# A change to a kernel

A Trainium2 kernel in raw Bass. Each change is traced through the code before it is run; then its result is given, and at the end why.

## The inputs

From the reference program:

~~~python
D_MODEL = 1024
BATCH = 1
SEQ = 512
DEPTH = 2
DEC_BATCH = 8
DEC_SEQ = 4
PAST_LEN = 512
PAGE_SIZE = 128
N_A_LAYERS = DEPTH // 2
N_B_LAYERS = DEPTH - N_A_LAYERS
CHUNK = 128
E_A = 2 * D_MODEL
N_GROUPS_A = 8
GROUP_A = E_A // N_GROUPS_A
N_HEADS = 16
HEAD_DIM = 64
E_B = N_HEADS * HEAD_DIM
Q_BLOCK = 128
PLE_DIM = 256
SB_BIAS_INIT = -7.0
EPS = 1e-6
kernel_name = "yoco_gmlp_stickbreaking_step"
_drawn_inputs = setup_inputs
def setup_inputs(seed: int = 0) -> dict:
    key = jax.random.key(seed)
    ks = jax.random.split(key, 24)
    f32 = jnp.float32
    n_pages = PAST_LEN // PAGE_SIZE
    n_used = DEC_BATCH * n_pages
    n_pool = n_used + n_used // 4
    nrm = lambda k, shape, s: (jax.random.normal(k, shape, f32) * s).astype(f32)
    page_table = jax.random.permutation(ks[4], n_pool)[:n_used].reshape(DEC_BATCH, n_pages).astype(jnp.int32)
    return {
        "x_prompt": nrm(ks[0], (BATCH, SEQ, D_MODEL), 1.0),
        "x_sample": nrm(ks[1], (DEC_BATCH, DEC_SEQ, D_MODEL), 1.0),
        "cache_k": nrm(ks[2], (n_pool, PAGE_SIZE, N_HEADS, HEAD_DIM), 1.0),
        "cache_v": nrm(ks[3], (n_pool, PAGE_SIZE, N_HEADS, HEAD_DIM), 1.0),
        "page_table": page_table,
        "p_prompt": nrm(ks[5], (DEPTH, BATCH, SEQ, PLE_DIM), 1.0),
        "p_sample": nrm(ks[6], (DEPTH, DEC_BATCH, DEC_SEQ, PLE_DIM), 1.0),
        "g_norm": 1.0 + nrm(ks[7], (DEPTH, D_MODEL), 0.02),
        "w_in_a": nrm(ks[8], (N_A_LAYERS, D_MODEL, 3 * E_A), D_MODEL ** -0.5),
        "ln_v_g": 1.0 + nrm(ks[9], (N_A_LAYERS, E_A), 0.02),
        "ln_v_b": nrm(ks[10], (N_A_LAYERS, E_A), 0.02),
        "w_spatial": nrm(ks[11], (N_A_LAYERS, N_GROUPS_A, CHUNK, CHUNK), CHUNK ** -0.5),
        "b_spatial": nrm(ks[12], (N_A_LAYERS, N_GROUPS_A, CHUNK), 0.02),
        "w_out_a": nrm(ks[13], (N_A_LAYERS, E_A, D_MODEL), 0.5 * E_A ** -0.5),
        "g_kv": 1.0 + nrm(ks[14], (D_MODEL,), 0.02),
        "w_kv": nrm(ks[15], (D_MODEL, 2 * E_B), D_MODEL ** -0.5),
        "w_in_b": nrm(ks[16], (N_B_LAYERS, D_MODEL, 2 * E_B), D_MODEL ** -0.5),
        "w_out_b": nrm(ks[17], (N_B_LAYERS, E_B, D_MODEL), E_B ** -0.5),
        "b_sb": SB_BIAS_INIT + nrm(ks[22], (N_B_LAYERS, N_HEADS), 0.1),
        "w_ple": nrm(ks[18], (DEPTH, PLE_DIM, D_MODEL), 0.5 * PLE_DIM ** -0.5),
        "g_ple": 1.0 + nrm(ks[19], (DEPTH, D_MODEL), 0.02),
        "w_ple_gate": nrm(ks[20], (DEPTH, D_MODEL, D_MODEL), D_MODEL ** -0.5),
        "g_final": 1.0 + nrm(ks[21], (D_MODEL,), 0.02),
    }
def setup_inputs(seed=0):
    import zlib
    import numpy as np
    out = dict(_drawn_inputs(seed))
    spreads = {}
    factors = {'cache_k': 24.12,
     'g_norm': 2.781,
     'ln_v_g': 7.79,
     'ln_v_b': 7.985,
     'b_spatial': 8.0,
     'g_kv': 8.229,
     'b_sb': 64.0,
     'g_ple': 64.0,
     'g_final': 7.525,
     'cache_v': 8.0,
     'w_in_b': 8.0,
     'w_out_b': 8.0}
    for name, (base, spread) in spreads.items():
        noise = np.random.default_rng([zlib.crc32(name.encode()), seed]).standard_normal(out[name].shape)
        drawn = base * np.exp(spread * noise) if base else spread * noise
        out[name] = __import__('jax').numpy.asarray(drawn.astype(out[name].dtype))
    for name, factor in factors.items():
        out[name] = (out[name] * factor).astype(out[name].dtype)
    return out
~~~

## The kernel

This version passes the check below. Parts that the changes do not touch are left out, as marked.

~~~python
from contextlib import ExitStack, contextmanager
import concourse.bass as bass
from concourse import mybir
F32 = mybir.dt.float32
F32R = mybir.dt.float32r
BF16 = mybir.dt.bfloat16
I32 = mybir.dt.int32
ACT = mybir.ActivationFunctionType
ALU = mybir.AluOpType
P = 128
SLOTS = 4
AHEAD = 3
# ... lines 13 to 16 left out
        self.before, self.here, self.reg, self.per = start, 0, None, 0
# ... lines 18 to 30 left out
def repeat(eng, turns, *counts):
    with eng.Fori(0, turns) as i:
        for c, per in counts:
            c.before, c.here, c.reg, c.per = c.before + c.here, 0, i, per
        yield i
        for c, per in counts:
            assert c.here == per, (c.here, per)
    for c, per in counts:
        c.before, c.here, c.reg, c.per = c.before + per * turns, 0, None, 0
def build(nc, x_prompt, x_sample, cache_k, cache_v, page_table, p_prompt, p_sample, g_norm, w_in_a, ln_v_g,
          ln_v_b, w_spatial, b_spatial, w_out_a, g_kv, w_kv, w_in_b, w_out_b, b_sb, w_ple, g_ple, w_ple_gate,
          g_final, y_prompt, y_sample, k_prompt, v_prompt, k_sample, v_sample, chunk_v_sample):
    D = g_kv.shape[0]
    TP = x_prompt.shape[1]
    NB, NQ = x_sample.shape[0], x_sample.shape[1]
    NS = NB * NQ
    T = TP + NS
    TH = T // 2
    KT = D // P
    E_A = ln_v_g.shape[1]
    NG = w_spatial.shape[1]
    NH = b_sb.shape[1]
    DH = D // NH
    NP = NH // 2
    QB = TP // P
    TT = QB + 1
# ... lines 57 to 60 left out
    HALF = E_A // D
# ... lines 62 to 64 left out
    assert TH * 2 == T and TP == QB * P and D == KT * P and E_A == HALF * D and NP == KT
    assert g_norm.shape[0] == 2 and PAGES == QB and SCALE == 0.125 and NG == HALF * 4
    w_in_a_v = w_in_a[0].rearrange("(kt p) n -> p kt n", p=P)
    w_out_a_v = w_out_a[0].rearrange("(hf kt p) n -> hf p kt n", p=P, hf=HALF)
# ... lines 69 to 80 left out
    N_AV = E_A // P
    N_UG = 2 * KT
    N_PL = KT
    END_AV = N_AV
    END_A = N_AV + HALF * (N_UG + KT)
# ... lines 86 to 89 left out
    with ExitStack() as ctx:
# ... lines 91 to 93 left out
        def size(shape):
            n = 4
            for s in shape[1:]:
                n *= s
            return n + (-n) % 32
        def place(name, shape, dt=F32, at=None):
            where = top[0] if at is None else at[0]
            t = nc.alloc_sbuf_tensor_at(name, shape, dt, offset=where)
            if at is None:
                top[0] += size(shape)
            else:
                at[0] += size(shape)
# ... lines 106 to 117 left out
        N_COL = 2 * KT + KT + 2 * KT + KT + 2 * (E_A // P)
        cols = place("cols", [P, N_COL])
        bias = place("bias", [P, NH])
# ... lines 121 to 126 left out
        ln_s = place("ln_s", [P, 4, TT])
# ... lines 128 to 136 left out
        ln_g_c = col(E_A // P)
        ln_b_c = col(E_A // P)
# ... lines 139 to 142 left out
        assert top[0] - ms_at >= size([NS, D])
        ks_nat = place("ks_nat", [NS, D], F32, [ms_at])
        sumsq = place("sumsq", [P, T])
        raw = place("raw", [P, SLOTS, KT, P])
        w_hi = place("w_hi", [P, SLOTS, KT, P], F32R)
        w_lo = place("w_lo", [P, SLOTS, KT, P], F32R)
        at_x0, at_x1 = [top[0]], [top[0] + 2 * size([P, KT, T])]
        top[0] += 4 * size([P, KT, T])
        x1_base = at_x1[0]
        x0_base = at_x0[0]
        act_hi = [place("act_hi0", [P, KT, T], F32R, at_x0), None]
        act_lo = [place("act_lo0", [P, KT, T], F32R, at_x0), None]
        act_hi[1] = place("act_hi1", [P, KT, T], F32R, at_x1)
        act_lo[1] = place("act_lo1", [P, KT, T], F32R, at_x1)
        at = [x1_base]
        vt = place("vt", [P, 2, T], F32, at)
        ws_nat = place("ws_nat", [P, NG, P], F32, at)
        params = place("params", [N_COL, P], F32, at)
        lng_bc = place("lng_bc", [NS, E_A], F32, at)
        lnb_bc = place("lnb_bc", [NS, E_A], F32, at)
        assert at[0] <= at_x1[0]
        area = top[0]
        at = [area]
        v_nat = place("v_nat", [P, TT, E_A], F32, at)
        vhat = place("vhat", [P, 2, TT, P], F32, at)
        ws_t = place("ws_t", [P, NG, P], F32, at)
        ws_ts = place("ws_ts", [NS, NG, NB, NQ], F32, at)
        row_sum = place("row_sum", [P, NG, P + NS], F32, at)
        bs_bc = place("bs_bc", [P, NG, P + NS], F32, at)
        bs_ln = place("bs_ln", [P, P + NS], F32, at)
        u_r = place("u_r", [P, T], F32, at)
        g_r = place("g_r", [P, T], F32, at)
        assert at[0] - size([P, T]) > area + size([P, TT, E_A])
        s_t = place("s_t", [P, T], F32, at)
        v_out = place("v_out", [NS, E_A], F32, at)
        ends = [at[0]]
        at = [area]
        x_nat = place("x_nat", [P, TT, D], F32, at)
        diag = place("diag", [P, TT, P], F32, at)
        assert at[0] <= area + size([P, TT, E_A])
        at = [area]
# ... lines 184 to 193 left out
        at = [area]
# ... lines 195 to 211 left out
        at_s = [max(at[0], ats[0] + size([NS, NH, NS]) + size([P, NP, QZ]) + size([P, NP, 2, NS]) +
                    3 * size([NS, NH, NS]))]
# ... lines 214 to 218 left out
        vs_nat = place("vs_nat", [NS, D], F32, at_s)
# ... lines 220 to 233 left out
        at = [x1_base]
# ... lines 235 to 238 left out
        assert at[0] <= at_x1[0]
        at = [x0_base]
        y_t = place("y_t", [P, KT, T], F32, at)
        at = [max(ends[1], area)]
# ... lines 243 to 247 left out
        zb = [ctx.enter_context(nc.psum_tensor(f"zb{n}", [P, 512], F32)) for n in range(2)]
# ... lines 249 to 252 left out
        def wait_apart(eng, semaphore, value):
            if isinstance(value, int):
# ... lines 255 to 278 left out
        acc_read = sem("acc_read")
# ... lines 280 to 288 left out
        x_lo = sem("x_lo")
# ... lines 290 to 305 left out
        vout_step = sem("vout_step")
        vout_done = sem("vout_done")
        out_done = sem("out_done")
        ks_out = sem("ks_out")
# ... lines 310 to 361 left out
        ACC_PL0 = ACC_UG + HALF * (N_UG + KT) + PKT
        ACC_B = ACC_PL0 + KT
        ACC_S = ACC_B + 4 * NP + 2
        ACC_BO = ACC_S + PKT
# ... lines 366 to 368 left out
        def tokens(t):
            return slice(t * P, (t + 1) * P) if t < QB else slice(TP, T)
        def sl(n):
            return slice(n, n + 1) if isinstance(n, int) else bass.ds(n, 1)
# ... lines 373 to 376 left out
        def bias_of(a, e):
            return bias[:, sl(a * 2 + e)]
        block = ctx.enter_context(nc.Block())
        @block.sync
        def _(sp):
# ... lines 382 to 394 left out
            for src, n in ((g_norm[0], KT), (g_norm[1], KT), (g_kv, KT), (g_ple[0], KT), (g_ple[1], KT),
                           (g_final, KT), (ln_v_g[0], E_A // P), (ln_v_b[0], E_A // P)):
                sp.dma_start(params[r:r + n, :], src.rearrange("(r c) -> r c", c=P)).then_inc(params_in, 16)
                r += n
            for k in range(SLOTS):
                load(w_in_a_v[:, :, E_A + k * P:E_A + (k + 1) * P])
            sp.dma_start(ws_nat[:, :, :], w_spatial[0].rearrange("g t s -> t g s")).then_inc(small_in, 16)
            sp.dma_start(bs_bc[:, :, 0:P], rows(b_spatial[0], P)).then_inc(small_in, 16)
            sp.dma_start(bias[:, :], rows(b_sb[0], P)).then_inc(small_in, 16)
            sp.dma_start(lng_bc[:, :], rows(ln_v_g[0], NS)).then_inc(small_in, 16)
            sp.dma_start(lnb_bc[:, :], rows(ln_v_b[0], NS)).then_inc(small_in, 16)
# ... lines 406 to 411 left out
            with repeat(sp, N_AV // SLOTS - 1, (panel, SLOTS)) as i:
                for k in range(SLOTS):
                    load(w_in_a_v[:, :, bass.ds(i * (SLOTS * P) + (E_A + (SLOTS + k) * P), P)])
# ... lines 415 to 419 left out
            for hf in range(HALF):
                with repeat(sp, N_UG // SLOTS, (panel, SLOTS)) as i:
                    for k in range(SLOTS):
                        at0 = hf * D + (k // 2) * P + (k % 2) * 2 * E_A
                        load(w_in_a_v[:, :, bass.ds(i * (2 * P) + at0, P)])
                if hf == HALF - 1:
                    for n in range(KT):
# ... lines 427 to 429 left out
                        load(w_out_a_v[hf][:, :, n * P:(n + 1) * P])
                    continue
                with repeat(sp, KT // SLOTS, (panel, SLOTS)) as i:
                    for k in range(SLOTS):
                        load(w_out_a_v[hf][:, :, bass.ds(i * (SLOTS * P) + k * P, P)])
                if hf == 0:
                    sp.wait_ge(vout_done, 1)
                    sp.dma_start(chunk_v_sample[0].rearrange("b q e -> (b q) e"), v_out[:, :]).then_inc(out_done, 16)
# ... lines 438 to 441 left out
            def load_pair(i):
                for k in range(2):
                    load(w_kv_v[:, :, bass.ds(i * P + k * D, P)] if not isinstance(i, int) else
                         w_kv_v[:, :, i * P + k * D:i * P + k * D + P])
                for k in range(2):
                    load(w_in_b_v[:, :, bass.ds(i * P + k * D, P)] if not isinstance(i, int) else
                         w_in_b_v[:, :, i * P + k * D:i * P + k * D + P])
            def store_pair(i, b):
                sp.wait_ge(turn_read, i * 2 + 2)
                cs = bass.ds(i * P, P) if not isinstance(i, int) else slice(i * P, (i + 1) * P)
                sp.dma_start(kp_v[:, :, cs], k_nat[:, b, :, :]).then_inc(kv_out[b], 16)
                sp.dma_start(vp_v[:, :, cs], vb_nat[:, b, :, :]).then_inc(kv_out[b], 16)
            load_pair(0)
            load_pair(1)
            with repeat(sp, NP // 2 - 1, (panel, 8)) as m:
                for b in range(2):
                    load_pair(m * 2 + (2 + b))
                    store_pair(m * 2 + b, b)
            for n in range(AHEAD):
# ... lines 461 to 466 stand in the diff
            def load_keys(b):
                for g in range(PAGES):
                    src = ck_v[bass.ds(page_of(b, g), 1), :, :].rearrange("a t d -> t (a d)")
                    sp.dma_start(kpage[b % 2][:, g, :], src).then_inc(k_in[b % 2], 16)
            def load_values(b):
                for g in range(PAGES):
                    src = cv_v[bass.ds(page_of(b, g), 1), :, :].rearrange("a t d -> t (a d)")
                    sp.dma_start(vpage[b % 2][:, g, :], src).then_inc(v_in[b % 2], 16)
# ... lines 475 to 483 stand in the diff
            load_keys(1)
            load_values(1)
            for b in range(2, NB + 1):
                if b < NB:
                    sp.wait_ge(keyed, (b - 1) * KEYS)
                    load_keys(b)
                if b > 2:
                    sp.wait_ge(v_full, (b - 2) * 2)
                    load_values(b - 1)
            sp.wait_ge(zrow_full, NB)
            embed_inputs(1)
            for n in range(AHEAD, KT):
                load(w_out_b_v[:, :, n * P:(n + 1) * P])
            embed_panels(1)
            for t in range(TT):
                sp.wait_ge(acc_read, ACC_Y + t + 1 + 2)
                if t < QB:
                    sp.dma_start(yp_v[:, t, :], y_nat[:, t, :]).then_inc(out_done, 16)
                else:
                    sp.dma_start(y_sample.rearrange("b q d -> (b q) d"), y_nat[0:NS, t, :]).then_inc(out_done, 16)
            sp.wait_ge(ks_out, 16)
            sp.wait_ge(out_done, 16 * (2 + TT))
            assert panel.now() == END
        @block.gpsimd
        def _(pool):
# ... lines 509 to 554 left out
            def scale(gain):
# ... lines 556 to 561 left out
                pool.tensor_tensor(raw[:, s, :, :], raw[:, s, :, :], gain[:, :, None].to_broadcast([P, KT, P]),
                                   ALU.mult).then_inc(raw_scaled, 1)
                panel.step()
            def scale_next():
                p = panel.before + panel.here
                assert scaled(p)
                if panel.reg is not None:
                    for t in range(turns[0]):
                        assert gain_of(p + t * panel.per) is gain_of(p)
                scale(gain_of(p))
            turns = [0]
            sq_scratch = [g_r]
            def squares(n, embedded=False):
# ... lines 575 to 582 left out
                if n == 0:
                    pool.tensor_tensor(sumsq[:, :], hn, hn, ALU.mult).then_inc(squared, 1)
                    return
                pool.wait_ge(squared, sq_n.now(-1))
                pool.tensor_tensor(sq_scratch[0][:, :], hn, hn, ALU.mult).then_inc(sq_step, 1)
                sq_steps.step()
                pool.wait_ge(sq_step, sq_steps.now())
                pool.tensor_tensor(sumsq[:, :], sumsq[:, :], sq_scratch[0][:, :], ALU.add).then_inc(squared, 1)
            sq_steps = Count()
            accs.step(N_START)
            pool.wait_ge(acc_read, ACC_WS + 2)
            pool.affine_select(out=ws_t[:, :, :], in_=ws_t[:, :, :], compare_op=ALU.is_ge, fill=0.0, base=0,
                               pattern=[[0, NG], [1, P]], channel_multiplier=-1).then_inc(ws_masked, 1)
            pool.wait_ge(small_in, 80)
# ... lines 597 to 617 stand in the diff
            accs.step(ACC_PL0 - KT - N_START)
            for n in range(KT):
                squares(n)
            sq_scratch[0] = sq_a
            def embed(layer):
                for n in range(KT):
                    if layer == 0 and n >= KT - AHEAD:
                        scale_next()
                    if n > 0:
                        squares(n - 1, True)
                squares(KT - 1, True)
            panel.step(END_PL0)
            embed(0)
            turns[0] = NP - 1
            with repeat(pool, turns[0], (panel, 4)):
# ... lines 633 to 636 left out
            pool.wait_ge(acc_read, ACC_S - 2 + 2)
# ... lines 638 to 640 left out
            for e in range(2):
                r = slice(e * DH, (e + 1) * DH)
# ... lines 643 to 651 left out
            def queries(b):
                for e in range(2):
                    r = slice(e * DH, (e + 1) * DH)
# ... lines 655 to 671 left out
        def _(act):
# ... lines 673 to 684 left out
            def split_x(n, into, gain=None, embedded=False):
# ... lines 686 to 691 left out
                if gain is None:
                    nc.scalar.activation(act_hi[into][:, sl(n), :], h[:, sl(n), :], ACT.Copy).then_inc(x_hi, 1)
                else:
                    nc.scalar.activation(act_hi[into][:, sl(n), :], h[:, sl(n), :], ACT.Identity,
                                         scale=gain[:, sl(n)]).then_inc(x_hi, 1)
            def exp_and_log():
                nc.scalar.preload_act_table_set("natural_log_exp_and_others")
            def root():
# ... lines 700 to 702 left out
                for c in range(2):
                    ins = nc.scalar.activation(rinv[:, c * TH:(c + 1) * TH], zb[c][:, 0:TH], ACT.Ln, scale=1.0 / D,
                                               bias=eps[:, 0:1])
                ins.then_inc(logged, 1)
                norms.step()
                act.wait_ge(logged, norms.now())
                nc.scalar.activation(rinv[:, :], rinv[:, :], ACT.Exp, scale=-0.5).then_inc(rooted, 1)
# ... lines 710 to 727 left out
            nc.scalar.activation(ln_s[:, 1, :], ln_s[:, 0, :], ACT.Ln).then_inc(x_root, 1)
            act.wait_ge(x_root, 1)
            nc.scalar.activation(ln_s[:, 1, :], ln_s[:, 1, :], ACT.Exp, scale=-0.5).then_inc(x_root, 1)
            act.wait_ge(h_in, TT)
            act.wait_ge(acc_read, accs.now(2))
            for n in range(KT):
                nc.scalar.activation(act_hi[0][:, n, :], h[:, n, :], ACT.Identity, scale=g_norm_c[0][:, n:n + 1])\
                    .then_inc(x_hi, 1)
            for _ in range(AHEAD - 1):
                split_next()
            with repeat(act, N_AV // SLOTS, (panel, SLOTS)):
                for k in range(SLOTS):
                    split_next()
# ... lines 741 to 756 stand in the diff
                accs.step(2)
                act.wait_ge(acc_read, accs.now(2))
# ... lines 759 to 774 stand in the diff
                    split_p(0)
                if hf == 0:
                    with repeat(act, KT // SLOTS, (panel, SLOTS), (accs, SLOTS)):
                        for k in range(SLOTS):
                            split_next()
                            accs.step()
                else:
                    with repeat(act, KT // SLOTS, (panel, SLOTS), (accs, SLOTS)) as i:
                        for k in range(SLOTS):
                            split_x(i * SLOTS + k, 0, g_ple_c[0])
                            split_next()
            def embed(layer):
                for n in range(KT):
                    if n == 0:
                        if layer == 1:
                            act.wait_ge(ks_out, 16)
# ... lines 791 to 798 left out
            def embedded(layer, n):
# ... lines 800 to 804 left out
                nc.scalar.activation(y_t[:, n, :], h[:, n, :], ACT.Identity, scale=g_final_c[:, n:n + 1])\
# ... lines 806 to 809 left out
            def logs(j, a):
                w = (j + 1) * P
                z = [absz[j % 2][:, e, 0:w] for e in range(2)]
                for e in range(2):
                    blk.step()
                    wait_apart(act, z_full, blk.now())
                    nc.scalar.activation(z[e], z_ring[j % 2][e][:, 0:w], ACT.Abs, bias=bias_of(a, e))\
                        .then_inc(act_step, 1)
                    ah.step()
                for e in range(2):
                    act.wait_ge(act_step, ah.now(e - 1))
                    nc.scalar.activation(z[e], z[e], ACT.Exp, scale=-1.0).then_inc(act_step, 1)
                ah.step(2)
                for e in range(2):
                    act.wait_ge(act_step, ah.now(e - 1))
                    nc.scalar.activation(z[e], z[e], ACT.Ln, bias=1.0).then_inc(log_done, 1)
            def weights(j, a):
                w = (j + 1) * P
                for e in range(2):
                    wblk.step()
                    wait_apart(act, after_done, wblk.now())
                    nc.scalar.activation(wts[:, e, 0:w], z_ring[j % 2][e][:, 0:w], ACT.Exp, bias=bias_of(a, e))\
                        .then_inc(exp_done, 1)
            def pair_step(i, par, dense, att, prev):
# ... lines 834 to 845 left out
                if dense:
# ... lines 847 to 849 left out
                    nc.scalar.activation(silu_s[:, sl(i), :].rearrange("p a t -> p (a t)"), gb_r[:, TP:T], ACT.Silu)\
# ... lines 851 to 856 left out
            def out_hi(a):
                wait_apart(act, o_read, opair.now(2))
                nc.scalar.activation(act_hi[0][:, sl(a), 0:TP].rearrange("p a t -> p (a t)"), o_s[:, :], ACT.Copy)\
# ... lines 860 to 862 left out
            with repeat(act, NP // 2 - 1, (panel, 8), (blk, 4 * QB), (wblk, 4 * QB), (ah, 8 * QB), (accs, 8),
# ... lines 864 to 867 left out
            first_acc = ACC_S % 2
            def logs_s(dst):
                ah.step()
                act.wait_ge(act_step, ah.now())
                nc.scalar.activation(dst, dst, ACT.Exp, scale=-1.0).then_inc(act_step, 1)
                ah.step()
                act.wait_ge(act_step, ah.now())
                nc.scalar.activation(dst, dst, ACT.Ln, bias=1.0).then_inc(logs_done, 1)
# ... lines 876 to 913 left out
            nc.scalar.activation(act_hi[0][:, :, TP:T], os_s[:, :, :], ACT.Copy).then_inc(o_hi, 1)
            accs.step(ACC_BO - PKT - ACC_S)
            split_p(1)
            with repeat(act, KT // SLOTS, (panel, SLOTS), (accs, SLOTS)) as i:
# ... lines 918 to 923 left out
            nc.scalar.activation(ln_s[:, 1, :], ln_s[:, 0, :], ACT.Sqrt).then_inc(rooted, 1)
        @block.tensor
        def _(pe):
# ... lines 927 to 944 left out
            def gemm_by_halves(a, ready, value):
# ... lines 946 to 948 left out
                for c in range(2):
                    if c == 1:
                        pe.wait_ge(ready, value)
                    for kt in range(KT):
                        for wt, xt in ((w_hi, act_hi[a]), (w_hi, act_lo[a]), (w_lo, act_hi[a])):
                            mm = pe.matmul(t[:, c, 0:TH], wt[:, s, kt, :], xt[:, kt, c * TH:(c + 1) * TH],
                                           start=kt == 0 and wt is w_hi and xt is act_hi[a],
# ... lines 956 to 958 left out
            def gemm(a, split=None, sum_at=None):
                pe.wait_ge(lo_made, panel.now(1))
                t = take_acc()
                s = panel.slot(SLOTS)
                products(t, s, act_hi[a], act_lo[a], range(KT), True, True, split, sum_at).then_inc(panel_done, 1)
                panel.step()
# ... lines 965 to 992 left out
            def value_tiles(first=False):
                for k in range(SLOTS + 1):
                    if k < SLOTS:
                        gemm(0, 0 if first and k == 0 else None)
                    if first and k == 0:
# ... lines 998 to 1008 left out
            for half in range(2):
                t = take_acc()
                for g in range(NG // 2):
                    mm = pe.transpose(t[:, 0, g * P:(g + 1) * P], ws_nat[:, half * (NG // 2) + g, :], ident[:, :])
# ... lines 1013 to 1017 left out
            pe.matmul(t[0:NS, 0, 0:NG * NQ], rep[:, :, :], ws_t[:, :, 0:NQ], start=True, stop=True)\
# ... lines 1019 to 1025 left out
            pe.matmul(t[:, 0, 0:NG * NS], ones[0:NS, :], ws_ts[:, :, :, :], start=True, stop=True)\
                .then_inc(turned, 1)
            with repeat(pe, N_AV // SLOTS - 2, (panel, SLOTS), (accs, 2 * SLOTS)):
                value_tiles()
            ytile = Count()
            def turn_p(layer):
                pe.wait_ge(p_in, 16 * TT * (layer + 1))
                for kt in range(PKT):
                    t = take_acc()
                    for c in range(QB):
                        pe.transpose(t[:, 0, c * P:(c + 1) * P], p_nat[:, c, kt * P:(kt + 1) * P], ident[:, :])
                    pe.transpose(t[:, 1, 0:NS], p_nat[0:NS, QB, kt * P:(kt + 1) * P], ident[0:NS, 0:NS])\
                        .then_inc(turned, 1)
# ... lines 1039 to 1045 stand in the diff
                pe.matmul(ob[k][:, 0:NS], vhat[0:NS, k, QB, :],
# ... lines 1047 to 1056 stand in the diff
                with repeat(pe, KT // SLOTS, (panel, SLOTS), (accs, SLOTS)):
                    for k in range(SLOTS):
                        gemm(1, KT * (1 + hf) if k == 0 else None)
            def embed(layer, a):
                for n in range(KT):
                    if n > 0:
                        gemm(a)
                    else:
                        gemm(a, KT * (3 + layer * 2), KT - 1)
                        pe.wait_ge(wp_lo_made, layer + 1)
                    t = ob_pair
                    pe.wait_ge(ple_read, layer * KT + n)
                    cs = slice(n * P, (n + 1) * P)
                    for kt in range(PKT):
                        for wt, xt in ((wp_hi, p_hi), (wp_hi, p_lo), (wp_lo, p_hi)):
                            for c in range(2):
                                mm = pe.matmul(t[:, c, 0:TH], wt[:, kt, cs], xt[:, kt, c * TH:(c + 1) * TH],
# ... lines 1074 to 1097 left out
            def logits(j, par):
# ... lines 1099 to 1104 left out
                for e in range(2):
                    r = slice(e * DH, (e + 1) * DH)
# ... lines 1107 to 1127 left out
            def values(j, par):
# ... lines 1129 to 1134 left out
                for e in range(2):
                    r = slice(e * DH, (e + 1) * DH)
# ... lines 1137 to 1140 left out
            def pair_step(par, dense, att, prev, first=False):
                for j in range(QB):
                    if dense:
                        s = panel.slot(SLOTS)
                        pe.wait_ge(lo_made, panel.now(1))
                        t = take_dense(j if first else None)
                        split = KT * 4 if first and j == 0 else None
                        products(t, s, act_hi[1], act_lo[1], range(0, KT // 2), True, False, split)
                    if att and j < QB - 1:
                        logits(j + 1, 1 - par)
                    if dense and j == QB - 1:
                        if first:
                            pe.wait_ge(acc_read, accs.now(1))
                        logits(0, par)
                    if dense:
                        products(t, s, act_hi[1], act_lo[1], range(KT // 2, KT), False, True, split,
                                 KT - 1 if first and j == 0 else None).then_inc(panel_done, 1)
# ... lines 1158 to 1162 left out
                    if dense and j in (1, 2):
                        if first:
# ... lines 1165 to 1174 left out
            with repeat(pe, NP // 2 - 1, (panel, 8), (accs, 8), (trn, 4), (blk, 4 * QB), (wblk, 4 * QB), (opair, 2)):
# ... lines 1176 to 1179 left out
            assert accs.now() == ACC_S
            def keys(b, two):
                if two == 0:
                    pe.wait_ge(k_in[b % 2], (b // 2 + 1) * (16 * PAGES))
                if b == 0 and two < 2:
                    pe.wait_ge(acc_read, ACC_S + 2)
# ... lines 1186 to 1226 left out
            def values_s(b, c):
# ... lines 1228 to 1230 left out
                cs = slice(c * D // 2, (c + 1) * D // 2)
                for g in range(PAGES):
                    mm = pe.matmul(v_bank[c][g * QZ:(g + 1) * QZ, :], ws_b[:, g, c * QZ:(c + 1) * QZ],
                                   vpage[b % 2][:, g, cs], start=True, stop=True)
# ... lines 1235 to 1276 left out
            for hp in range(NP):
                mm = pe.matmul(ob[1][:, hp * 2 * NS:(hp + 1) * 2 * NS], vs_nat[:, hp * P:(hp + 1) * P],
# ... lines 1279 to 1288 left out
            for n in range(KT):
                if n == 0:
                    gemm_by_halves(0, o_lo, NP + 1)
                else:
                    gemm(0)
# ... lines 1294 to 1311 left out
        def _(dve):
            panel, done, accs, turns, own, xt = Count(), Count(), Count(), Count(), Count(), Count()
# ... lines 1314 to 1327 left out
            def turn():
                turns.step()
                dve.wait_ge(turned, turns.now())
                t = acc[accs.slot(2)]
                accs.step()
                return t
            def lo_x(n, into, src=None, gain=None):
                xt.step()
                dve.wait_ge(x_hi, xt.now())
                one = lambda x: x[:, sl(n), :].rearrange("p a t -> p (a t)")
                if gain is None:
                    dve.tensor_tensor(one(act_lo[into]), one(h) if src is None else src[:, :],
                                      one(act_hi[into]).bitcast(F32), ALU.subtract).then_inc(x_lo, 1)
                else:
                    dve.scalar_tensor_tensor(one(act_lo[into]), one(h), gain[:, sl(n)],
                                             one(act_hi[into]).bitcast(F32), ALU.mult, ALU.subtract).then_inc(x_lo, 1)
            def add_product(n):
                t = product()
                hn = halves(h[:, sl(n), :].rearrange("p a t -> p (a t)"))
                dve.tensor_tensor(hn, both(t), hn, ALU.add).then_inc(acc_read, 1)
            def self_wait(ins):
                ins.then_inc(vec, 1)
# ... lines 1350 to 1355 left out
            def newton(r, m, scratch):
                self_wait(dve.tensor_tensor(scratch, r, r, ALU.mult))
                self_wait(dve.scalar_tensor_tensor(scratch, scratch, -0.5, m, ALU.mult, ALU.mult))
                self_wait(dve.scalar_tensor_tensor(r, scratch, 1.5, r, ALU.add, ALU.mult))
            def rms():
                norms.step()
                dve.wait_ge(logged, norms.now())
                for c in range(2):
                    dve.tensor_scalar(ms[:, c * TH:(c + 1) * TH], zb[c][:, 0:TH], 1.0 / D, EPS, ALU.mult, ALU.add)
# ... lines 1365 to 1368 left out
            for c in range(TT):
                n = P if c < QB else NS
                dve.wait_ge(x_in[c], 16)
                for c2 in range(2):
                    ins = dve.bn_stats(bst[0:n, c, c2, :], x_nat[0:n, c, c2 * 512:(c2 + 1) * 512])
            self_wait(ins)
            dve.wait_ge(const_set, N_CONST)
            for c in range(TT):
                n = P if c < QB else NS
                ins = dve.bn_aggr(mv[0:n, c, :], bst[0:n, c, 0:2, :].rearrange("p a s -> p (a s)"))
            self_wait(ins)
            self_wait(dve.tensor_tensor(ln_s[:, 0, :], mv[:, :, 0], mv[:, :, 0], ALU.mult))
            dve.scalar_tensor_tensor(ln_s[:, 0, :], ln_s[:, 0, :], EPS, mv[:, :, 1], ALU.add, ALU.add)\
                .then_inc(x_mean, 1)
            turns.step(TT)
            accs.step(TT)
            t = turn()
# ... lines 1386 to 1388 left out
            newton(ln_s[:, 1, :], ln_s[:, 0, :], ln_s[:, 2, :])
            for c in range(TT):
                n = P if c < QB else NS
                ins = dve.tensor_scalar(diag[0:n, c, 0:n], ident[0:n, 0:n], ln_s[0:n, 1, c:c + 1], None, ALU.mult)
            ins.then_inc(diag_set, 1)
# ... lines 1394 to 1400 left out
            def value_tiles(i, between=None):
                for k in range(SLOTS + 1):
                    if k < SLOTS:
                        split_next()
                        t = product()
                        dve.tensor_tensor(halves(vt[:, k % 2, :]), both(t), halves(rinv[:, :]), ALU.mult)\
                            .then_inc(acc_read, 1)
                    if k > 0:
                        t = turn()
                        cs = bass.ds(i * (SLOTS * P) + (k - 1) * P, P)
                        dve.tensor_copy(v_nat[0:NS, QB, cs], t[0:NS, 1, 0:P])
                        dve.tensor_copy(v_nat[:, 0:QB, cs], t[:, 0, :].rearrange("p (c n) -> p c n", n=P))\
# ... lines 1413 to 1416 left out
                for tt in range(TT):
                    n = P if tt < QB else NS
                    ins = dve.bn_stats(bst[0:n, tt, bass.ds(i, 1), :].rearrange("p a s -> p (a s)"),
                                       v_nat[0:n, tt, bass.ds(i * (SLOTS * P), SLOTS * P)])
                ins.then_inc(stats_done, 1)
            def spatial_turned():
                for half in range(2):
                    t = turn()
                    dve.tensor_copy(ws_t[:, half * (NG // 2):(half + 1) * (NG // 2), :], t[:, 0, :])\
                        .then_inc(acc_read, 1)
            def spatial_summed():
                t = turn()
                dve.tensor_tensor(ws_ts[:, :, :, :],
                                  t[0:NS, 0, 0:NG * NQ].rearrange("p (g q) -> p g q", q=NQ)[:, :, None, :]
                                  .to_broadcast([NS, NG, NB, NQ]),
                                  blockdiag[:, None, :, :].to_broadcast([NS, NG, NB, NQ]), ALU.mult)\
                    .then_inc(acc_read, 1)
                for half in range(2):
                    t = turn()
                    dve.tensor_copy(row_sum[:, half * 4:half * 4 + 4, 0:P], t[:, 0, :].rearrange("p (g t) -> p g t", t=P))\
                        .then_inc(acc_read, 1)
                t = turn()
                dve.tensor_copy(row_sum[:, :, P:P + NS], t[:, 0, 0:NG * NS].rearrange("p (g t) -> p g t", t=NS))\
# ... lines 1440 to 1442 left out
            with repeat(dve, N_AV // SLOTS - 2, (panel, SLOTS), (done, SLOTS), (accs, 2 * SLOTS), (turns, SLOTS)) as i:
                value_tiles(i + 2)
            dve.wait_ge(stats_done, N_AV // SLOTS)
            for tt in range(TT):
                n = P if tt < QB else NS
                ins = dve.bn_aggr(mv[0:n, tt, :], bst[0:n, tt, :, :].rearrange("p a s -> p (a s)"))
            self_wait(ins)
            dve.tensor_scalar(ln_s[:, 0, :], mv[:, :, 1], EPS, None, ALU.add).then_inc(normed, 1)
            roots.step()
            dve.wait_ge(rooted, roots.now())
            inverse_root(ln_s[:, 1, :], ln_s[:, 0, :], ln_s[:, 2, :])
            dve.tensor_copy(ln_s[:, 2, :], ln_s[:, 1, :])
            dve.scalar_tensor_tensor(ln_s[:, 3, :], mv[:, :, 0], -1.0, ln_s[:, 1, :], ALU.mult, ALU.mult)\
# ... lines 1456 to 1458 left out
            def turned_p():
                for kt in range(PKT):
                    t = turn()
# ... lines 1462 to 1471 left out
            ytile = Count()
            def mixed_tiles(i, hf, last=False):
                for k in range(2):
                    j = i * 2 + (hf * KT + k)
                    split_next()
                    t = product()
                    dve.tensor_tensor(halves(u_r[:, :]), both(t), halves(rinv[:, :]), ALU.mult)\
                        .then_inc(acc_read, 1)
                    gs = bass.ds(i + hf * (NG // 2), 1)
                    self_wait(dve.scalar_tensor_tensor(
                        bs_ln[:, :], row_sum[:, gs, :].rearrange("p a t -> p (a t)"), ln_b_c[:, bass.ds(j, 1)],
                        bs_bc[:, gs, :].rearrange("p a t -> p (a t)"), ALU.mult, ALU.add))
                    ytile.step()
                    dve.wait_ge(mixed, ytile.now())
                    dve.scalar_tensor_tensor(s_t[:, TP:T], ob[k][:, 0:NS], ln_g_c[:, bass.ds(j, 1)],
                                             bs_ln[:, P:P + NS], ALU.mult, ALU.add)
                    dve.scalar_tensor_tensor(
                        s_t[:, 0:TP].rearrange("p (c t) -> p c t", t=P),
                        zb[k][:, :].rearrange("p (c t) -> p c t", t=P), ln_g_c[:, bass.ds(j, 1)],
                        bs_ln[:, None, 0:P].to_broadcast([P, QB, P]), ALU.mult, ALU.add).then_inc(s_ready, 1)
                    split_next()
                    t = product()
                    dve.tensor_tensor(halves(g_r[:, :]), both(t), halves(rinv[:, :]), ALU.mult)\
                        .then_inc(acc_read, 1)
                    if last and k == 1:
                        turned_p()
                    lo_x(i * 2 + k, 1, s_t)
            for hf in range(HALF):
                turns_ug = N_UG // SLOTS - (1 if hf == HALF - 1 else 0)
                with repeat(dve, turns_ug, (panel, SLOTS), (done, SLOTS), (accs, SLOTS), (ytile, 2), (xt, 2),
                            (own, 2)) as i:
                    mixed_tiles(i, hf)
                if hf == HALF - 1:
                    mixed_tiles(turns_ug, hf, True)
                if hf == HALF - 1:
                    split_p(0)
                if hf < HALF - 1:
                    with repeat(dve, KT // SLOTS, (panel, SLOTS), (done, SLOTS), (accs, SLOTS)) as i:
# ... lines 1510 to 1512 left out
                else:
                    with repeat(dve, KT // SLOTS, (panel, SLOTS), (done, SLOTS), (accs, SLOTS), (xt, SLOTS)) as i:
# ... lines 1515 to 1518 left out
            def embed(layer):
                for n in range(KT):
# ... lines 1521 to 1524 left out
                    dve.tensor_tensor(halves(g), both(t), halves(rinv[:, :]), ALU.mult).then_inc(acc_read, 1)
# ... lines 1526 to 1528 left out
                    turns.step()
                    dve.wait_ge(turned, turns.now())
                    dve.wait_ge(gate_sig, layer * KT + n + 1)
                    dve.tensor_tensor(halves(g), both(ob_pair), halves(g), ALU.mult).then_inc(ple_read, 1)
                    dve.wait_ge(ple_read, layer * KT + n + 1)
                    dve.tensor_tensor(h[:, n, :], h[:, n, :], g, ALU.add).then_inc(h_new, 1)
# ... lines 1535 to 1539 left out
            def relu_z(j, a):
                w = (j + 1) * P
                for e in range(2):
                    dve.wait_ge(act_step, blk.now() * 2 + e + 1)
                    dve.tensor_scalar(relz[j % 2][:, e, 0:w], z_ring[j % 2][e][:, 0:w], bias_of(a, e), 0.0, ALU.add,
                                      ALU.max).then_inc(rel_done, 1)
            def softplus(j, par):
                w = (j + 1) * P
                a = soft_at(j, par)
                for e in range(2):
# ... lines 1550 to 1553 left out
                    dve.tensor_tensor(soft_hi[:, e, a:a + w], r, z, ALU.add).then_inc(soft_done, 1)
                    dve.tensor_tensor(r, r, z, ALU.add).then_inc(soft_done, 1)
# ... lines 1556 to 1558 left out
            def out_gated(par):
# ... lines 1560 to 1562 left out
                dve.tensor_tensor(o_s[:, :], o_bank[:, :], silu_g[:, par, :], ALU.mult).then_inc(o_read, 1)
            def out_low(a):
                dve.wait_ge(o_read, opair.now(2))
                dve.wait_ge(o_hi, opair.now())
                one = lambda x: x[:, sl(a), 0:TP].rearrange("p a t -> p (a t)")
                dve.tensor_tensor(one(act_lo[0]), o_s[:, :], one(act_hi[0]).bitcast(F32), ALU.subtract)\
                    .then_inc(o_lo, 1)
            def turned_pair(dst, par):
                turns.step()
                dve.wait_ge(turned, turns.now())
                dve.tensor_copy(dst[:, par, :, :], turn_bank[:, :].rearrange("p (c n) -> p c n", n=P))\
                    .then_inc(turn_read, 1)
            def turned_sample(dst):
                turns.step()
                dve.wait_ge(turned, turns.now())
                accs.step()
                dve.tensor_copy(dst[:, :], acc[0][0:NS, :, :].rearrange("p a t -> p (a t)")).then_inc(acc_read, 1)
            def evacuate(j, i, par, att, first=False):
# ... lines 1581 to 1583 left out
                t = acc[j % 2 if first else 0]
                new = t[:, 1, TH - NS:TH]
                one = lambda x: x[:, sl(i), :].rearrange("p a t -> p (a t)")
                if j == 0:
                    dve.tensor_tensor(one(kts), new, rinv[:, TP:T], ALU.mult)
                    dve.tensor_tensor(halves(kt_t[:, par, :]), both(t), halves(rinv[:, :]), ALU.mult)\
                        .then_inc(acc_read, 1)
                if j == 1:
                    dve.tensor_tensor(one(vts), new, rinv[:, TP:T], ALU.mult)
                    dve.tensor_tensor(halves(vt_t[:, :]), both(t), halves(rinv[:, :]), ALU.mult)\
                        .then_inc(acc_read, 1)
                if j == 2:
                    dve.scalar_tensor_tensor(one(qts), new, SCALE, rinv[:, TP:T], ALU.mult, ALU.mult)
                    dve.scalar_tensor_tensor(halves(qt_t[:, par, :]), both(t), SCALE, halves(rinv[:, :]),
                                             ALU.mult, ALU.mult).then_inc(acc_read, 1)
                if j == 3:
                    if att:
                        dve.wait_ge(sg_ready, i)
                    dve.tensor_tensor(halves(gb_r[:, :]), both(t), halves(rinv[:, :]), ALU.mult)\
                        .then_inc(acc_read, 1)
            def pair_step(i, par, dense, att, prev, stored, first=False):
                for j in range(QB):
# ... lines 1606 to 1609 left out
                    if dense:
                        evacuate(j, i, par, att, first)
# ... lines 1612 to 1627 left out
                    if not dense and j < 2:
                        turned_sample((ks_nat, vs_nat)[j])
# ... lines 1630 to 1634 left out
            with repeat(dve, NP // 2 - 1, (panel, 8), (done, 8), (accs, 8), (turns, 4), (blk, 4 * QB),
# ... lines 1636 to 1639 left out
            first_acc = ACC_S % 2
# ... lines 1641 to 1644 left out
            def logits_out(b):
# ... lines 1646 to 1648 left out
                dve.tensor_scalar(z_row[:, :], ob[0][:, :], bias_row[:, 0:1], None, ALU.add).then_inc(zrow_read, 1)
            def soft_b(b):
                dve.wait_ge(logs_done, b + 2)
                dve.scalar_tensor_tensor(sp_b[:, :, :].rearrange("p g n -> p (g n)"), zb[0][:, 0:PAGES * HQ], 0.0,
                                         sp_b[:, :, :].rearrange("p g n -> p (g n)"), ALU.max, ALU.add)\
                    .then_inc(softs_done, 1)
            def outputs(b):
                dve.wait_ge(os_full, b + 2)
                for e in range(2):
                    r = slice(e * DH, (e + 1) * DH)
                    ov = zb[1][r, 0:HQ].rearrange("p (a e q) -> p a e q", e=2, q=NQ)[:, :, e, :]
                    ins = dve.tensor_tensor(os_s[r, :, b * NQ:(b + 1) * NQ], ov, on_s[r, :, b * NQ:(b + 1) * NQ],
                                            ALU.add)
                ins.then_inc(os_read, 1)
# ... lines 1663 to 1682 left out
            dve.tensor_tensor(xs_n[:, :, :], z, bc, ALU.add).then_inc(xs_done, 1)
# ... lines 1684 to 1688 left out
            dve.tensor_tensor(xs_n[:, :, :], z, bc, ALU.add).then_inc(ds_done, 1)
# ... lines 1690 to 1692 left out
            for e in range(2):
                r = slice(e * DH, (e + 1) * DH)
                ins = dve.tensor_copy(on_s[r, :, :], ob[1][r, :].rearrange("p (a e n) -> p a e n", e=2, n=NS)[:, :, e, :])
            ins.then_inc(os_read, 1)
# ... lines 1697 to 1704 left out
            dve.tensor_tensor(os_s[:, :, :], os_s[:, :, :], silu_s[:, :, :], ALU.mult).then_inc(os_sum, 1)
# ... lines 1706 to 1725 left out
            for tt in range(TT):
                n = P if tt < QB else NS
                t = turn()
                dve.tensor_scalar(y_nat[0:n, tt, :].rearrange("p (c n) -> p c n", c=2), t[0:n, :, :],
                                  ln_s[0:n, 1, tt:tt + 1], None, ALU.mult).then_inc(acc_read, 1)
# ... lines 1731 to 1755 left out
~~~

## The check

Each version is built for the chip and then run in the instruction-level simulator with its race detector on. The run must end, and the outputs must be finite and agree with the reference within bounds. A version can fail by a data race, a semaphore race, a deadlock, NaN or inf, wrong values, a read of memory that it has not written, or a refusal by the build. The simulator fills memory that was never written with NaN and refuses most reads of bytes that still belong to an earlier tile.

## Change 1, to the kernel above

~~~diff
--- before.py
+++ after.py
@@ -461,6 +461,9 @@
                 load(w_out_b_v[:, :, n * P:(n + 1) * P])
             store_pair(NP - 2, 0)
             store_pair(NP - 1, 1)
+            sp.wait_ge(acc_read, ACC_S + 2)
+            sp.dma_start(k_sample.rearrange("b q h d -> (b q) (h d)"), ks_nat[:, :]).then_inc(ks_out, 16)
+            sp.dma_start(v_sample.rearrange("b q h d -> (b q) (h d)"), vs_nat[:, :]).then_inc(out_done, 16)
             sp.wait_ge(pages_in, 16)
             def page_of(b, g):
                 return sp.value_load(pages[0:1, b * PAGES + g:b * PAGES + g + 1], min_val=0, max_val=NPOOL - 1)
@@ -475,9 +478,6 @@
             sp.wait_ge(panel_done, END_B + SLOTS)
             load_keys(0)
             load_values(0)
-            sp.wait_ge(acc_read, ACC_S + 2)
-            sp.dma_start(k_sample.rearrange("b q h d -> (b q) (h d)"), ks_nat[:, :]).then_inc(ks_out, 16)
-            sp.dma_start(v_sample.rearrange("b q h d -> (b q) (h d)"), vs_nat[:, :]).then_inc(out_done, 16)
             sp.wait_ge(o_lo, NP)
             sp.wait_ge(kv_out[0], 16 * NP)
             sp.wait_ge(kv_out[1], 16 * NP)
@@ -597,21 +597,24 @@
             pool.tensor_copy(bs_bc[:, :, P:P + NS].rearrange("p g (b q) -> p g b q", q=NQ),
                              bs_bc[:, :, 0:NQ][:, :, None, :].to_broadcast([P, NG, NB, NQ]))\
                 .then_inc(bs_ready, 1)
-            pool.wait_ge(vout_step, 1)
-            pool.tensor_tensor(v_out[:, :], v_out[:, :], lng_bc[:, :], ALU.mult).then_inc(vout_step, 1)
-            pool.wait_ge(vout_step, 2)
-            pool.tensor_tensor(v_out[:, :], v_out[:, :], lnb_bc[:, :], ALU.add).then_inc(vout_done, 1)
             ytile = Count()
             def mix(hf):
-                def turn():
+                def turn(first=False):
                     for k in range(2):
+                        if first and k == 1:
+                            pool.wait_ge(vout_step, 1)
+                            pool.tensor_tensor(v_out[:, :], v_out[:, :], lng_bc[:, :], ALU.mult).then_inc(vout_step, 1)
+                            pool.wait_ge(vout_step, 2)
+                            pool.tensor_tensor(v_out[:, :], v_out[:, :], lnb_bc[:, :], ALU.add).then_inc(vout_done, 1)
                         ytile.step()
                         pool.wait_ge(s_ready, ytile.now())
                         pool.tensor_tensor(u_r[:, :], u_r[:, :], s_t[:, :], ALU.mult).then_inc(us_done, 1)
                         pool.wait_ge(us_done, ytile.now())
                         pool.wait_ge(silu_done, ytile.now())
                         pool.tensor_tensor(s_t[:, :], u_r[:, :], g_r[:, :], ALU.mult).then_inc(y_made, 1)
-                with repeat(pool, N_UG // SLOTS, (ytile, 2)):
+                if hf == 0:
+                    turn(True)
+                with repeat(pool, N_UG // SLOTS - (1 if hf == 0 else 0), (ytile, 2)):
                     turn()
             mix(0)
             mix(1)
@@ -741,16 +744,15 @@
             act.wait_ge(normed, 1)
             nc.scalar.activation(ln_s[:, 1, :], ln_s[:, 0, :], ACT.Sqrt).then_inc(rooted, 1)
             act.wait_ge(normed, 2)
-            nc.scalar.activation(v_out[:, :], v_nat[0:NS, QB, :], ACT.Identity, bias=ln_s[0:NS, 3, QB:QB + 1],
-                                 scale=ln_s[0:NS, 2, QB:QB + 1]).then_inc(vout_step, 1)
             ytile = Count()
             def normalise(j, k):
                 for t in range(TT):
                     n = P if t < QB else NS
-                    ins = nc.scalar.activation(vhat[0:n, k, t, :], v_nat[0:n, t, bass.ds(j * P, P)], ACT.Identity,
+                    cs = slice(j * P, (j + 1) * P) if isinstance(j, int) else bass.ds(j * P, P)
+                    ins = nc.scalar.activation(vhat[0:n, k, t, :], v_nat[0:n, t, cs], ACT.Identity,
                                                bias=ln_s[0:n, 3, t:t + 1], scale=ln_s[0:n, 2, t:t + 1])
                 ins.then_inc(vh_made, 1)
-            def mix_tile(j, jy, k, last=False):
+            def mix_tile(j, jy, k, last=False, first=False):
                 ytile.step()
                 split_next()
                 split_next()
@@ -759,16 +761,24 @@
                 nc.scalar.activation(g_r[:, :], g_r[:, :], ACT.Silu).then_inc(silu_done, 1)
                 if not last:
                     normalise(j + 1, 1 - k)
+                if first:
+                    nc.scalar.activation(v_out[:, :], v_nat[0:NS, QB, :], ACT.Identity, bias=ln_s[0:NS, 3, QB:QB + 1],
+                                         scale=ln_s[0:NS, 2, QB:QB + 1]).then_inc(vout_step, 1)
                 wait_apart(act, y_made, ytile.now())
-                nc.scalar.activation(act_hi[1][:, bass.ds(jy, 1), :].rearrange("p a t -> p (a t)"), s_t[:, :],
+                nc.scalar.activation(act_hi[1][:, sl(jy), :].rearrange("p a t -> p (a t)"), s_t[:, :],
                                      ACT.Copy).then_inc(x_hi, 1)
             accs.step(ACC_UG - 1 - TT)
             normalise(0, 0)
             for hf in range(HALF):
-                turns = N_UG // SLOTS - (1 if hf == HALF - 1 else 0)
-                with repeat(act, turns, (panel, SLOTS), (ytile, 2), (accs, 4)) as i:
+                if hf == 0:
+                    mix_tile(0, 0, 0, False, True)
+                    mix_tile(1, 1, 1)
+                with repeat(act, N_UG // SLOTS - 1, (panel, SLOTS), (ytile, 2), (accs, 4)) as i:
                     for k in range(2):
-                        mix_tile(i * 2 + (hf * KT + k), i * 2 + k, k)
+                        if hf == 0:
+                            mix_tile(i * 2 + (2 + k), i * 2 + (2 + k), k)
+                        else:
+                            mix_tile(i * 2 + (hf * KT + k), i * 2 + k, k)
                 if hf == HALF - 1:
                     for k in range(2):
                         mix_tile(HALF * KT - 2 + k, KT - 2 + k, k, k == 1)
@@ -1039,7 +1049,7 @@
             def spatial(k, g):
                 ytile.step()
                 pe.wait_ge(vh_made, ytile.now())
-                gs = bass.ds(g, 1)
+                gs = sl(g)
                 for c in range(QB):
                     pe.matmul(zb[k][:, c * P:(c + 1) * P], vhat[:, k, c, :], ws_t[:, gs, :].rearrange("p a t -> p (a t)"),
                               start=True, stop=True)
@@ -1047,10 +1057,17 @@
                           ws_ts[:, gs, :, :].rearrange("p a b q -> p (a b q)"), start=True, stop=True)\
                     .then_inc(mixed, 1)
             for hf in range(HALF):
-                with repeat(pe, N_UG // SLOTS, (panel, SLOTS), (accs, 4), (ytile, 2)) as i:
+                if hf == 0:
+                    gemm(0)
+                    gemm(0)
+                    spatial(0, 0)
+                    gemm(0)
+                    spatial(1, 0)
+                    gemm(0)
+                with repeat(pe, N_UG // SLOTS - (1 if hf == 0 else 0), (panel, SLOTS), (accs, 4), (ytile, 2)) as i:
                     for k in range(2):
                         gemm(0)
-                        spatial(k, i + hf * (NG // 2))
+                        spatial(k, i + (1 if hf == 0 else NG // 2))
                         gemm(0)
                 if hf == HALF - 1:
                     turn_p(0)
~~~

### Trace

1. The diff, hunk by hunk.
- SP: the `ks_nat` and `vs_nat` stores move ahead of `pages_in`, the `panel_done` wait and `load_keys(0)`; they touch `ks_out`, `out_done` and `acc_read`.
- Pool: the two `v_out` operations (reading `lng_bc`, `lnb_bc`; `vout_step`, `vout_done`) move from before `mix` to between tile 0 and tile 1 of the first `turn`; trip 0 of half 0 is peeled.
- ACT: `v_out` activation moves after `normalise(1, 1)` in tile 0; `cs` and `sl(jy)` accept integers; tiles 0 and 1 are peeled.
- PE: `gs = sl(g)`; trip 0 of half 0 is peeled, with the second gemm before `spatial(0, 0)`; loop indices shift by one group.

2. SP move. Could waiting `acc_read >= ACC_S + 2` earlier hold back something that its producer needs? The increments come from `turned_sample((ks_nat, vs_nat)[j])` in the last, non-dense pair step. PE asserts `accs.now() == ACC_S` before defining `keys`, and `keys(0, ...)` itself waits for `ACC_S + 2`, so the page loads are not inputs of the transposes. The `w_out_b` panels issued so far are the same `AHEAD` as before, and both last `store_pair` calls stay in front. No cycle is visible. The source bytes are written before the store by that same wait. The total in `16 * (2 + TT)` is unchanged, and the `chunk_v_sample` store stays earlier on SP.

3. PE peel. Old order of a trip: gemm, spatial 0, gemm, gemm, spatial 1, gemm. New order: gemm, gemm, spatial 0, gemm, spatial 1, gemm. Does the second gemm lack an accumulator? There are two `acc` slots. Gemms 1 and 2 take both; DVE reads gemm 1 as `u_r`, then waits `mixed` 1, which spatial 0 gives after gemm 2. Spatial 0 needs `vh_made` 1 from `normalise(0, 0)`. Gemm 3 needs the slot of gemm 1, already read. Spatial 1 needs `vh_made` 2, given by `normalise(1, 1)` in ACT tile 0 after gemm 2's product is read, which needs only `mixed` 1. The chain advances. Panels: gemm 2 needs the second panel split, and three were split ahead.

4. Indices. Half 0 has `N_UG // SLOTS` = 16/4 = 4 trips. The peel uses g = 0, the loop gives `i + 1` = 1, 2, 3. Half 1 runs four trips with g = 4..7. ACT: the peel has j = 0, 1; the loop j = 2..7; half 1's loop has three trips, j = 8..13, then 14, 15 with jy 6, 7. Every tile is covered once. Pool: 1 + 3 trips in half 0 and 4 in half 1, two tiles each, makes 16. These counts agree with DVE's 4 + 3 + 1 trips.

5. Could the new Pool wait deadlock? Pool finishes tile 0 with `y_made` 1, then waits `vout_step` 1. ACT issues that activation after `normalise(1, 1)` and before its own `wait_apart(act, y_made, 1)`. It needs nothing from Pool's tile 1. No cycle.

6. Who owns the bytes of `lng_bc` and `lnb_bc` at the new time? They sit at `x1_base`, the same base as `act_hi[1]` and `act_lo[1]`. With T = 544, KT = 8, NG = 8, E_A = 2048, the offsets in bytes are:
- `vt`: 2·544·4 = 4352, range 0..4352.
- `ws_nat`: 8·128·4 = 4096, range 4352..8448.
- `params`: 512, range 8448..8960.
- `lng_bc`: 8192, range 8960..17152.
- `lnb_bc`: 8192, range 17152..25344.
- `act_hi[1]`: 8·544·4 = 17408, range 0..17408.
- `act_lo[1]`: range 17408..34816.
One n-slice is 2176 bytes. `act_hi[1]` slice 0 is 0..2176, clear of both. `act_lo[1]` slice 0 is 17408..19584, which lies inside `lnb_bc`, columns 64 to 607, on its partitions 0..31.

7. When is `act_lo[1]` slice 0 written? DVE's `mixed_tiles` for k = 0 ends with `lo_x(i * 2 + k, 1, s_t)`, that is `lo_x(0, 1, s_t)`. It waits `x_hi` for ACT's copy of `s_t` into `act_hi[1]` slice 0. ACT makes that copy after `vout_step` 1 is issued and after `y_made` 1.

8. Was it ordered before? Pool formerly ran both `v_out` operations, with a wait for `vout_step` 2 between them, ahead of tile 0. Is Pool's read then complete before `y_made` 1? The final add came earlier on Pool's queue, and each core works its own share in order, so the add's share preceded the share that raises `y_made` 1. That chain ended before ACT's `x_hi` and DVE's write.

9. Is it ordered now? Pool: tile 0's last multiply raises `y_made` 1. Then comes `pool.wait_ge(vout_step, 1)`, the `lng_bc` multiply, `pool.wait_ge(vout_step, 2)`, and only then the add that reads `lnb_bc`. Meanwhile `y_made` 1 releases ACT's copy, `x_hi` releases DVE's `lo_x`, and that writes slice 0. Does any wait on this path include the add? `vout_done` is waited for in the printed code only by SP, after half 0's panels. ACT's printed statements between `y_made` and the copy hold none; `lo_x` is printed whole and waits only `x_hi`. `mixed_tiles` is printed whole too: `mixed`, the products, `split_next` and `self_wait` on DVE's own instruction, none of which can need the add for tile 0. Nothing closes it.

10. Likely timing: ACT's copy is 544 elements and DVE's subtract another 544, about one microsecond each or less. Pool's multiply is 2048 two-input elements; the Trainium skill's GPSIMD reference measures 4497 ns for an fp32 add of that size. So the DVE write tends to land before or during the add, and `v_out` columns 64..607 would take residuals instead of the LayerNorm bias: wrong `chunk_v_sample` values as well. The same overlap continues for `lng_bc`: `act_hi[1]` slice 4 starts at 8704, reaching past 8960, but tile 4 follows Pool's tile 1 and so is ordered after both reads. DVE's slice 1 of `act_lo[1]` needs `y_made` 2, likewise ordered.

11. Remaining: `v_out` itself and `v_nat` do not overlap the buffers written in tile 0 (`u_r`, `g_r`, `s_t` lie past `v_nat`), and ACT's later read of `v_nat` precedes its own `x_hi`. These close.

12. Weighing: the only open point is Pool's read of `lnb_bc` against DVE's write of `act_lo[1]` slice 0, unordered on every schedule. Wrong values follow from the same cause, but with the race detector on, the data race should be reported first.

Verdict before the run: it fails with a data race (chance of passing: 4 in 100).

### Result

The version failed with a data race.

~~~text
RaceCondition: Single-core race (core 0)
READ(lnb_bc_85) without proper synchronization with prior op WRITE(act_lo1_80) which is DVE instruction #149, but this READ is only synchronized with DVE instructions through #148.
Prior Instruction I-9299 : DVE TensorTensor out=[dt.float32r@act_lo1_80_set:R[DVE_tmp_9306][[4352, 128], [1, 544]]] in=[dt.float32@s_t_95_set:[[544, 128], [1, 544]], dt.float32@act_hi1_79_set:R[DVE_tmp_9304][[4352, 128], [1, 544]]] op=AluOpType.subtract  update:S[x_lo]++1
Current Instruction I-1515 :  PL TensorTensor wait:S[vout_step]>=2 out=[dt.float32@v_out_96_set:[[2048, 32], [1, 2048]]] in=[dt.float32@v_out_96_set:[[2048, 32], [1, 2048]], dt.float32@lnb_bc_85_set:[[2048, 32], [1, 2048]]] op=AluOpType.add  update:S[vout_done]++1
~~~

## Trying a fix

Step 9 found this: the message's write is DVE's `lo_x(0, 1, s_t)` into `act_lo1`, its read Pool's `lnb_bc` add behind `vout_step` 2. The add must precede the Pool multiply raising `y_made` 1, on which that write depends through `x_hi`.

~~~diff
--- before.py
+++ after.py
@@ -602,9 +602,4 @@
                 def turn(first=False):
                     for k in range(2):
-                        if first and k == 1:
-                            pool.wait_ge(vout_step, 1)
-                            pool.tensor_tensor(v_out[:, :], v_out[:, :], lng_bc[:, :], ALU.mult).then_inc(vout_step, 1)
-                            pool.wait_ge(vout_step, 2)
-                            pool.tensor_tensor(v_out[:, :], v_out[:, :], lnb_bc[:, :], ALU.add).then_inc(vout_done, 1)
                         ytile.step()
                         pool.wait_ge(s_ready, ytile.now())
@@ -612,4 +607,9 @@
                         pool.wait_ge(us_done, ytile.now())
                         pool.wait_ge(silu_done, ytile.now())
+                        if first and k == 0:
+                            pool.wait_ge(vout_step, 1)
+                            pool.tensor_tensor(v_out[:, :], v_out[:, :], lng_bc[:, :], ALU.mult).then_inc(vout_step, 1)
+                            pool.wait_ge(vout_step, 2)
+                            pool.tensor_tensor(v_out[:, :], v_out[:, :], lnb_bc[:, :], ALU.add).then_inc(vout_done, 1)
                         pool.tensor_tensor(s_t[:, :], u_r[:, :], g_r[:, :], ALU.mult).then_inc(y_made, 1)
                 if hf == 0:
~~~

Both `v_out` operations now stand before the multiply that raises `y_made` 1, so ACT's copy and DVE's `lo_x` follow the add, as in the passing kernel. ACT issues `vout_step` 1 before it waits for `y_made` 1, so Pool's wait adds no cycle. All counts and addresses stay as they were. The remaining risk is a second fault in the left-out lines around the peeled tiles or the moved stores. Chance of passing: 90 in 100.

The patched version passed the check.

The run confirms in the simulator, not on a chip, that the add placed ahead of the multiply raising `y_made` 1 cures the race. It gives up part of the change: tile 0's second Pool multiply again waits for both `v_out` operations, though the first does not. "The add must precede the Pool multiply" is too strong: `dve.wait_ge(vout_done, 1)` before the first `lo_x` would also order the pair.

## Why change 1 failed

A write that is to follow another engine's read of the same bytes must be ordered, directly or through other waits, behind a semaphore raised after that read. The Trainium skill's GPSIMD reference supports the use of `y_made` 1: each core works its instructions in order, and completion needs all eight cores. Before the change, the add's place ahead of that increment protected slice 0.

A chip could give wrong values (not run): in the failing version no chain of semaphore waits orders the write after the read, and bias columns 64 to 607 could be residuals in `chunk_v_sample`.

The trace in hindsight. The forecast was right. Steps 6, 7 and 9 decided it: the byte ranges, the `x_hi` chain to `lo_x(0, 1, s_t)`, and the missing wait on the add. The recount agrees: 17152, 17408, 19584, and columns 64 to 607. Step 10 estimated that the write tends to land before or during the add, and the message does list the write as the prior operation. Steps 2, 3 and 9 lean partly on left-out lines; the message settles the doubt in step 9. The patched version keeps the earlier stores and the peeled trips of PE and ACT, and its passing result shows no deadlock or wrong tile from them in the simulator. It does not test the place that change 1 gave Pool's `v_out` operations, after tile 0.

To carry over. When a read is moved past a semaphore increment that releases other engines, list in bytes every buffer placed over the one it reads, and check whether that increment was what kept the first overwrite behind the read.
